# A change to a kernel

A Trainium2 kernel in Tile. Each change is traced through the code before it is run; then its result is given, and at the end why.

## The inputs

From the reference program:

~~~python
D_MODEL = 1024
BATCH = 1
SEQ = 1024
DEPTH = 1
MEM_LEN = 256
HG_HEADS = 8
HG_DK = 128
HG_DV = D_MODEL // HG_HEADS
HG_WIDTH = HG_HEADS * HG_DK
HG_VWIDTH = HG_HEADS * HG_DV
HG_CHUNK = 64
SWA_HEADS = 16
SWA_KV_HEADS = 2
SWA_HEAD_DIM = 64
SWA_GROUP = SWA_HEADS // SWA_KV_HEADS
SWA_WIDTH = SWA_HEADS * SWA_HEAD_DIM
SWA_KV_WIDTH = SWA_KV_HEADS * SWA_HEAD_DIM
SWA_WINDOW = 128
SWA_BLOCK = 128
MEM_HEADS = 4
MEM_HEAD_DIM = 256
MEM_WIDTH = MEM_HEADS * MEM_HEAD_DIM
N_BRANCHES = 3
NUM_BUCKETS = 32
MAX_DISTANCE = 128
D_FF = 4 * D_MODEL
LN_EPS = 1e-5
RMS_EPS = 1e-6
IN_SPLITS = (HG_WIDTH, HG_WIDTH, HG_VWIDTH, HG_VWIDTH, SWA_WIDTH, SWA_KV_WIDTH, SWA_KV_WIDTH, MEM_WIDTH, N_BRANCHES * D_MODEL)
IN_COLS = sum(IN_SPLITS)
kernel_name = "hybrid_hgrn2_swa_sink_memory_deepnorm"
_drawn_inputs = setup_inputs
def setup_inputs(seed: int = 0) -> dict:
    key = jax.random.key(seed)
    ks = jax.random.split(key, 18)
    beta = (8.0 * DEPTH) ** -0.25
    def nrm(k, shape, scale):
        return jax.random.normal(k, shape, jnp.float32) * scale
    return {
        "x": nrm(ks[0], (BATCH, SEQ, D_MODEL), 1.0),
        "mem": nrm(ks[1], (BATCH, MEM_LEN, D_MODEL), 1.0),
        "w_in": nrm(ks[2], (DEPTH, D_MODEL, IN_COLS), D_MODEL ** -0.5),
        "lb_logits": nrm(ks[3], (DEPTH + 1, HG_WIDTH), 0.1),
        "hg_norm_gain": 1.0 + nrm(ks[4], (DEPTH, HG_VWIDTH), 0.02),
        "swa_sinks": nrm(ks[5], (DEPTH, SWA_HEADS), 0.5),
        "rel_bias": nrm(ks[6], (NUM_BUCKETS, SWA_HEADS), 0.5),
        "w_mem_kv": nrm(ks[7], (DEPTH, D_MODEL, 2 * MEM_WIDTH), D_MODEL ** -0.5),
        "w_branch_hg": nrm(ks[8], (DEPTH, HG_VWIDTH, D_MODEL), HG_VWIDTH ** -0.5),
        "w_branch_swa": nrm(ks[9], (DEPTH, SWA_WIDTH, D_MODEL), SWA_WIDTH ** -0.5),
        "w_branch_mem": nrm(ks[10], (DEPTH, MEM_WIDTH, D_MODEL), MEM_WIDTH ** -0.5),
        "w_out": nrm(ks[11], (DEPTH, D_MODEL, D_MODEL), (D_MODEL ** -0.5) * beta),
        "ln1_g": 1.0 + nrm(ks[12], (DEPTH, D_MODEL), 0.02),
        "ln1_b": nrm(ks[13], (DEPTH, D_MODEL), 0.02),
        "w_up": nrm(ks[14], (DEPTH, D_MODEL, D_FF), D_MODEL ** -0.5),
        "w_down": nrm(ks[15], (DEPTH, D_FF, D_MODEL), (D_FF ** -0.5) * beta),
        "ln2_g": 1.0 + nrm(ks[16], (DEPTH, D_MODEL), 0.02),
        "ln2_b": nrm(ks[17], (DEPTH, D_MODEL), 0.02),
    }
def setup_inputs(seed=0):
    import zlib
    import numpy as np
    out = dict(_drawn_inputs(seed))
    spreads = {}
    factors = {'lb_logits': 3.799,
     'hg_norm_gain': 112.722,
     'swa_sinks': 200.0,
     'rel_bias': 22.088,
     'ln1_g': 2.775,
     'ln2_g': 23.324,
     'ln2_b': 23.481,
     'mem': 2.985,
     'w_mem_kv': 2.921,
     'w_branch_mem': 2.878,
     'ln1_b': 6.719,
     'w_branch_swa': 8.0}
    for name, (base, spread) in spreads.items():
        noise = np.random.default_rng([zlib.crc32(name.encode()), seed]).standard_normal(out[name].shape)
        drawn = base * np.exp(spread * noise) if base else spread * noise
        out[name] = __import__('jax').numpy.asarray(drawn.astype(out[name].dtype))
    for name, factor in factors.items():
        out[name] = (out[name] * factor).astype(out[name].dtype)
    return out
~~~

## The kernel

This version passes the check below. Parts that the changes do not touch are left out, as marked.

~~~python
import math
from contextlib import ExitStack
import concourse.bass as bass
import concourse.tile as tile
from concourse import mybir
from concourse._compat import with_exitstack
F32 = mybir.dt.float32
F32R = mybir.dt.float32r
I32 = mybir.dt.int32
AF = mybir.ActivationFunctionType
ALU = mybir.AluOpType
AX = mybir.AxisListType
P = 128
D = 1024
S = 1024
NK = D // P
TH = 512
NH = S // TH
NQ = TH // P
MEM = 256
NEG = -3.0e38
ALPHA = 2.0 ** 0.25
# ... lines 23 to 29 stand in the diff
    nc = tc.nc
    sb = ctx.enter_context(tc.tile_pool(name="sb", bufs=1))
    ps = ctx.enter_context(tc.tile_pool(name="ps", bufs=1, space=bass.MemoryType.PSUM))
    dr = ctx.enter_context(tc.tile_pool(name="dr", bufs=1, space=bass.MemoryType.DRAM))
    uid = [0]
    def nm(s):
        uid[0] += 1
        return f"{s}_{uid[0]}"
    BUFS = {"X": 2, "O": 2, "MG": 2, "BT": 2, "T": 4, "W": 4, "R": 4, "S": 2, "G": 4, "sm": 24}
    PB = {"z": 3, "s": 3, "t": 2}
    def st(tag, shape, dt=F32):
        return sb.tile(shape, dt, tag=tag, name=nm(tag), bufs=BUFS[tag])
    def const(name, shape, dt=F32):
        return sb.tile(shape, dt, tag="c_" + name, name=name, bufs=1)
    def pt(tag):
        return ps.tile([P, 512], F32, tag=tag, name=nm("p" + tag), bufs=PB[tag])
    def mm(o, l, r, start, stop, more=False):
        nc.tensor.matmul(o, lhsT=l, rhs=r, start=start, stop=stop, skip_group_check=more)
# ... lines 48 to 55 left out
    def split(hi, lo, src, lo_eng=None, hi_copy=None):
        (hi_copy or nc.scalar.copy)(hi, src)
        (lo_eng or nc.gpsimd).tensor_tensor(out=lo, in0=src, in1=f32(hi), op=ALU.subtract)
    def weight(src, lo_eng=None, hi_copy=None):
        raw = st("R", [P, 1024])
        nc.sync.dma_start(raw, src)
# ... lines 62 to 67 stand in the diff
        split(dst_hi, dst_lo, raw, lo_eng, hi_copy)
    def evict_split(hi, lo, src, scale=None):
        if scale is None:
            nc.scalar.copy(hi, src)
            nc.vector.tensor_tensor(out=lo, in0=src, in1=f32(hi), op=ALU.subtract)
        else:
            nc.scalar.activation(hi, src, AF.Copy, scale=scale)
            nc.vector.scalar_tensor_tensor(out=lo, in0=src, scalar=scale, in1=f32(hi), op0=ALU.mult,
                                           op1=ALU.subtract)
    def zt(src, xh, xl, o=None):
        w = weight(src)
        if o is None:
            o = pt("z")
        for k in range(NK):
            wh = w[:, 0, k * P:(k + 1) * P]
            wl = w[:, 1, k * P:(k + 1) * P]
            mm(o, wh, xh[:, k, :], k == 0, False)
            mm(o, wh, xl[:, k, :], False, False)
            mm(o, wl, xh[:, k, :], False, k == NK - 1)
        return o
    def zn(o, w, c, lh, ll):
        for n in range(4):
            ov = o[n // 2].rearrange("p (b c) -> p b c", b=2)[:, n % 2, :]
            ts = slice(n * P, (n + 1) * P)
            for k in range(4):
                rh, rl = w[:, 0, k * 256:(k + 1) * 256], w[:, 1, k * 256:(k + 1) * 256]
                mm(ov, lh[:, k, ts], rh, c == 0 and k == 0 and n % 2 == 0, False)
                mm(ov, lh[:, k, ts], rl, False, False)
                mm(ov, ll[:, k, ts], rh, False, c == 1 and n % 2 == 1 and k == 3)
    cst = const("cst", [P, 424])
    ident, causal, sinks = cst[:, 0:128], cst[:, 128:256], cst[:, 256:272]
# ... lines 99 to 105 stand in the diff
    nc.vector.memset(reset, 1.0)
    nc.vector.memset(reset.rearrange("p (c t) -> p c t", t=64)[:, :, 0:1], 0.0)
    at = const("at", [P, 4, P])
    nc.gpsimd.memset(at, 0.0)
    state = const("state", [P, 8, P])
    carry = const("carry", [P, 3, P], F32R)
    vv = const("vv", [P, 5, P])
    lb = const("lbv", [P, 8])
    c1 = const("c1", [P, 8])
    gainh = const("gainh", [P, 8])
    d_bias = dr.tile([16, 256], F32, name="d_bias")
    d_mkv = dr.tile([4, P, 1024], F32, name="d_mkv")
    d_h1 = dr.tile([8, P, 1024], F32, name="d_h1")
# ... lines 119 to 128 stand in the diff
    wraw = st("R", [P, 1024])
    mraw = st("MG", [P, 8, MEM])
    mraw = [mraw[:, 0:4], mraw[:, 4:8]]
    wfirst = st("W", [P, 2, 1024], F32R)
    for g in range(2):
        ws = slice(512 * g, 512 * g + 512)
        for u in range(2):
            us = slice(2 * u, 2 * u + 2)
            if u == 1:
                nc.sync.dma_start(wraw[:, ws], a["w_mk"][0][:, ws])
            nc.sync.dma_start(mraw[g][:, us], msrc[:, 4 * g + 2 * u:4 * g + 2 * u + 2, :])
# ... lines 140 to 146 stand in the diff
            w = wfirst if h == j == 0 else weight(a["w_mk"][2 * h + j], nc.vector)
            o = pt("z")
            for k in range(NK):
                wh = w[:, 0, k * P:(k + 1) * P]
                wl = w[:, 1, k * P:(k + 1) * P]
                xh, xl = mh[k // 4][:, k % 4, :], ml[k // 4][:, k % 4, :]
                mm(o[:, :MEM], wh, xh, k == 0, False)
                mm(o[:, :MEM], wh, xl, False, False)
                mm(o[:, :MEM], wl, xh, False, k == NK - 1)
            nc.scalar.copy(kv[:, j, :], o[:, :MEM])
        o = pt("s")
        ov = o.rearrange("p (b c) -> p b c", b=2)
        for c in range(2):
            w = weight(a["w_mv"][2 * h + c], nc.gpsimd if c and h else nc.vector)
            for b in range(2):
                for k in range(4):
# ... lines 163 to 166 left out
                    mm(ov[:, b, :], lh, rh, c == 0 and b == 0 and k == 0, False)
                    mm(ov[:, b, :], lh, rl, False, False)
                    mm(ov[:, b, :], ll, rh, False, c == 1 and b == 1 and k == 3)
        nc.vector.tensor_copy(kv[:, 2:4, :], ov)
        nc.sync.dma_start(d_mkv[h], kv.rearrange("p a b -> p (a b)"))
        if h == 0:
            nc.sync.dma_start(bcon, a["bcon"])
            nc.sync.dma_start(cst, a["cst"])
        if h == 2:
            pb = pt("t")
            mm(pb[:16, :256], bcon[:, 0:16], bcon[:, 16:272], True, True)
# ... lines 178 to 187 stand in the diff
    nc.vector.tensor_tensor(out=t2, in0=lbl[:, 1, :], in1=t0, op=ALU.subtract)
    nc.scalar.activation(t1, t1, AF.Exp)
    nc.scalar.activation(t2, t2, AF.Exp)
    nc.vector.tensor_tensor(out=t3, in0=t1, in1=t2, op=ALU.add)
    nc.vector.reciprocal(t3, t3)
    nc.vector.tensor_tensor(out=lb, in0=t1, in1=t3, op=ALU.mult)
# ... lines 194 to 199 stand in the diff
        pr = st("S", [P, 4, P])
        pm = strict.bitcast(I32).unsqueeze(1).broadcast_to([P, 2, P])
        def scores():
            mx, sm_, dn = small(4), small(4), small(4)
            ovs = [pt("s").rearrange("p (t s) -> p t s", t=2) for _ in range(2)]
            if first:
                for i in range(2):
                    nc.vector.memset(ovs[i][:, :, 0:P], NEG)
            for t in range(2):
                qs, ks = slice(n * P, (n + 1) * P), slice(n * P + s0, n * P + 256)
                for i in range(2):
                    mm(ovs[i][:, t, s0:], q[:, t, i, qs], kk[:, i, ks], True, False)
# ... lines 212 to 214 left out
            for i in range(2):
                nc.vector.copy_predicated(ovs[i][:, :, P:], pm, ovs[i][:, :, 0:P])
                for t in range(2):
                    j = 2 * t + i
                    jj = 4 * tp + j
                    nc.vector.tensor_tensor_reduce(
                        out=pr[:, j, :], in0=ovs[i][:, t, P:], in1=bt[:, jj, ::-1],
                        scale=1.0, scalar=sinks[:, jj:jj + 1], op0=ALU.add, op1=ALU.max,
                        accum_out=mx[:, j:j + 1])
            nc.vector.tensor_tensor(out=dn, in0=sinks[:, 4 * tp:4 * tp + 4], in1=mx, op=ALU.subtract)
            nc.vector.tensor_scalar(out=mx, in0=mx, scalar1=-1.0, scalar2=None, op0=ALU.mult)
            for j in range(4):
                nc.scalar.activation(pr[:, j, :], pr[:, j, :], AF.Exp, bias=mx[:, j:j + 1],
                                     accum_out=sm_[:, j:j + 1])
# ... lines 229 to 237 stand in the diff
                for t in range(2):
                    c = (i * 2 + t) * P
                    nc.tensor.transpose(o[:, c:c + P], pr[:, 2 * t + i, :], ident)
            nc.vector.tensor_tensor(out=px[:, 1, :].rearrange("p (j q) -> p j q", q=P),
                                    in0=o.rearrange("p (j q) -> p j q", q=P),
                                    in1=causal.unsqueeze(1).broadcast_to([P, 4, P]), op=ALU.mult)
# ... lines 244 to 253 stand in the diff
        bt = st("BT", [P, 16, P])
        nc.sync.dma_start(bt, bass.AP(tensor=d_bias[:].tensor, offset=d_bias[:].offset,
                                      ap=[[1, P], [256, 16], [1, P]]))
        kk = st("T", [P, 3, 640], F32R)
        if hf:
            nc.gpsimd.tensor_copy(kk[:, :, 0:128], f32(carry))
            nc.gpsimd.tensor_copy(vv[:, 0, :], vv[:, 4, :])
        o = zt(a["w_skv"][0], *x)
        for i in range(2):
            r, r2 = slice(64 * i, 64 * i + 64), slice(64 - 64 * i, 128 - 64 * i)
            nc.scalar.copy(kk[r, i, 128:640], o[r])
            nc.vector.tensor_copy(kk[r2, i, 128:640], o[r])
            nc.vector.tensor_tensor(out=kk[r, 2, 128:640], in0=o[r], in1=f32(kk[r, i, 128:640]), op=ALU.subtract)
# ... lines 267 to 271 left out
        def z_sq(q, tp, t):
            o = zt(a["w_sq"][2 * tp + t], *x)
            for i in range(2):
                r, r2 = slice(64 * i, 64 * i + 64), slice(64 - 64 * i, 128 - 64 * i)
                nc.scalar.activation(q[r, t, i, :], o[r], AF.Copy, scale=0.125)
                nc.vector.scalar_tensor_tensor(out=q[r2, t, i, :], in0=o[r], scalar=0.125, in1=f32(q[r, t, i, :]),
                                               op0=ALU.mult, op1=ALU.subtract)
        def z_gate(m):
            o = zt(a["w_gate"][8 + m], *x)
            nc.scalar.activation(merged[m // 4][:, m % 4, :], o, AF.Tanh, scale=0.5)
        q = st("T", [P, 2, 2, TH], F32R)
        z_sq(q, 0, 0)
        tv = pt("t")
        for n in range(NQ):
            nc.tensor.transpose(tv[:, n * P:(n + 1) * P], vt[:, n * P:(n + 1) * P], ident)
        nc.scalar.copy(vv[:, 1:5, :], tv.rearrange("p (n c) -> p n c", c=P))
        z_sq(q, 0, 1)
        while deferred:
            deferred.pop(0)()
# ... lines 291 to 330 stand in the diff
        t = mg if th is None else th
        nc.vector.scalar_tensor_tensor(out=t, in0=t, scalar=1.0, in1=o, op0=ALU.add, op1=ALU.mult)
        if th is not None:
            nc.gpsimd.tensor_tensor(out=mg, in0=mg, in1=th, op=ALU.add)
        return mg
    def mem_q(h, x):
        q = st("T", [P, 2, 2, TH], F32R)
        def z(t):
            o = zt(a["w_mq"][2 * h + t], *x)
            evict_split(q[:, t, 0, :], q[:, t, 1, :], o, 0.0625)
        return q, z
    def mem_head(h, q, oh, ol):
        wkv = weight(d_mkv[h])
# ... lines 344 to 346 left out
        def scores():
            for qp in range(2):
                pr = prs[qp]
# ... lines 350 to 352 left out
                for i in range(2):
                    n = 2 * qp + i
                    cs = slice(n * P, (n + 1) * P)
# ... lines 356 to 366 left out
        def rest():
            px = [st("BT", [P, 2, TH], F32R) for _ in range(2)]
            for qp in range(2):
                o = pt("t")
                ov = o.rearrange("p (b q) -> p b q", b=2)
                for b in range(2):
                    for i in range(2):
                        nc.tensor.transpose(ov[:, b, i * P:(i + 1) * P], prs[qp][:, i, b * P:(b + 1) * P], ident)
                cs = slice(2 * qp * P, (2 * qp + 2) * P)
                evict_split(px[0][:, :, cs], px[1][:, :, cs], ov)
            for t in range(2):
                o = pt("s")
                steps = [(b, vl, pl) for b in range(2) for vl, pl in ((0, 0), (0, 1), (1, 0))]
                for e, (b, vl, pl) in enumerate(steps):
# ... lines 381 to 397 stand in the diff
            for hh in range(4):
                nc.vector.tensor_tensor_scan(out=gg[:, hh, :], data0=reset, data1=gg[:, hh, :], initial=0.0,
                                             op0=ALU.mult, op1=ALU.add)
            nc.scalar.activation(el, gg.rearrange("p h (c t) -> p h c t", t=64)[:, :, :, 63], AF.Exp)
# ... lines 402 to 408 stand in the diff
        wk = st("BT", [P, 4, TH])
        qm, kt, sp, os_ = (wk[:, e, :] for e in range(4))
        sp = sp.rearrange("p (n d) -> p n d", d=P)
        osv = os_.rearrange("p (n d) -> p n d", d=P)
        km = fk[:, hh, :]
        box = {}
        def z_q():
            zq = zt(a["w_hq"][h], *x)
            nc.scalar.activation(qm, gg[:, hh, :], AF.Exp)
# ... lines 418 to 429 stand in the diff
                nc.tensor.transpose(ko[:, n * P:(n + 1) * P], km[:, n * P:(n + 1) * P], ident)
            nc.scalar.copy(kt, ko)
            ao = pt("s")
            for n in range(4):
                cs = slice(n * P, (n + 1) * P)
                mm(ao[:, cs], km[:, cs], qm[:, cs], True, True)
            nc.vector.copy_predicated(at, causal.bitcast(I32).unsqueeze(1).broadcast_to([P, 4, P]),
                                      ao.rearrange("p (n c) -> p n c", n=4))
            ko = pt("s")
            for n in range(4):
                mm(ko[:, n * P:(n + 1) * P], kt[:, n * P:(n + 1) * P], v[:, n, vs], True, True)
            am4 = small(4)
            nc.vector.tensor_tensor(out=am4[:, 0:3], in0=el[:, hh, 1:7:2], in1=el[:, hh, 2:8:2], op=ALU.mult)
            if hf:
                nc.vector.tensor_scalar(out=sp[:, 0, :], in0=state[:, h, :], scalar1=el[:, hh, 0:1],
                                        scalar2=None, op0=ALU.mult)
            for n in range(3 if hf else 4):
                dst = sp[:, n + 1, :] if n < 3 else state[:, h, :]
                sc = am4[:, n:n + 1] if n < 3 else el[:, hh, 7:8]
                if n == 0 and not hf:
                    nc.vector.tensor_scalar(out=dst, in0=ko[:, 0:P], scalar1=sc, scalar2=None, op0=ALU.mult)
                else:
                    nc.vector.tensor_tensor(out=dst, in0=ko[:, n * P:(n + 1) * P], in1=sp[:, n, :], op=ALU.add)
                    nc.vector.tensor_scalar(out=dst, in0=dst, scalar1=sc, scalar2=None, op0=ALU.mult)
        def outp():
            oo = pt("s")
            for n in range(4):
                mm(oo[:, n * P:(n + 1) * P], at[:, n, :], v[:, n, vs], n == 0, False)
# ... lines 458 to 463 stand in the diff
            rr = rsqrt(nc, small, ss, 1.0 / P, RMS_EPS, mhalf, 4)
            nc.vector.tensor_tensor(out=osv, in0=oo.rearrange("p (n d) -> p n d", d=P),
                                    in1=rr.unsqueeze(2).broadcast_to([P, 4, P]), op=ALU.mult)
        def last():
            to = pt("t")
            for n in range(4):
                nc.tensor.transpose(to[:, n * P:(n + 1) * P], os_[:, n * P:(n + 1) * P], ident)
            sg = box["sg"]
# ... lines 472 to 478 stand in the diff
        q0 = []
        def first_q(t):
            if not q0:
                q0.extend(mem_q(0, x))
            q0[1](t)
        ob_ = swa_phase(hf, x, merged, [lambda: first_q(0), lambda: first_q(1)])
        for m in range(8):
            proj("w_b1", m, ob_, merged)
# ... lines 487 to 493 stand in the diff
            if h < 3:
                q, zq = mem_q(h + 1, x)
# ... lines 496 to 542 stand in the diff
                mhi.append(st("BT", [P, 4, TH], F32R))
                mlo.append(st("T", [P, 4, TH], F32R))
            split(mhi[m // 4][:, m % 4, :], mlo[m // 4][:, m % 4, :], mg)
            if m == 5:
                nx = (st("X", [P, NK, TH], F32R), st("X", [P, NK, TH], F32R))
                nsrc = d_h1t if hf else xsrc[:, :, TH:2 * TH]
            if m >= 6:
                load_x(nsrc, m - 6, nx, nc.vector)
        x = nx
        if hf == 0:
            r = st("O", [P, 4, D])
# ... lines 554 to 561 left out
        for f in range(2):
            oo = [pt("ssst"[n] if f == 0 else "zzzt"[n]) for n in range(4)]
            cols = slice(f * 512, (f + 1) * 512)
# ... lines 565 to 581 left out
        def flip_h1(n, rb, hf=hf):
# ... lines 583 to 593 left out
            left = st("R", [P, 8, P])
            nc.sync.dma_start(left, d_h1t[:, :, ts])
            right = st("R", [P, 8, P])
            for g in range(2):
# ... lines 598 to 601 left out
                nc.scalar.copy(right[:, 4 * g:4 * g + 4, :], o.rearrange("p (k t) -> p k t", k=4))
            b11, b21, b12, b22 = left[:, 0:4], left[:, 4:8], right[:, 0:4], right[:, 4:8]
            def part(j, src, eng):
                hi, lo = xs[j]
                split(hi[:, :, ts], lo[:, :, ts], src, eng)
            part(3, b22, nc.vector)
            nc.vector.tensor_tensor(out=b11, in0=b12, in1=b11, op=ALU.subtract)
            part(5, b11, nc.gpsimd)
            nc.vector.tensor_tensor(out=b12, in0=b22, in1=b12, op=ALU.subtract)
            part(7, b12, nc.vector)
            nc.vector.tensor_tensor(out=b22, in0=b22, in1=b11, op=ALU.subtract)
            part(6, b22, nc.gpsimd)
# ... lines 614 to 625 stand in the diff
            nc.sync.dma_start(d_h1[4 * hf + n], rb)
# ... lines 627 to 663 stand in the diff
        nc.sync.dma_start(d_p1[i], s1)
        d = pt("s")
        prod(d, w1, 1, 2)
        c11 = st("G", [P, TH])
        add(c11, d, s1)
# ... lines 669 to 690 stand in the diff
        add(r1[:, H], r1[:, H], r0[:, L], ALU.subtract)
        w4 = st("W", [P, 2, 1024], F32R)
        split(w4[:, 0, L], w4[:, 1, L], r1[:, H], nc.vector)
        add(r0[:, H], r0[:, H], r1[:, H], ALU.subtract)
        w3 = halves(r0, nc.gpsimd)
        o = pt("z")
        if i >= EARLY:
            prod(o, w1, 0, 1)
            s1 = snap(o)
        if late[0]:
            late[0]()
        if i >= EARLY:
# ... lines 703 to 708 left out
        s2 = snap(o) if i >= EARLY else plus(o, p1)
# ... lines 710 to 712 left out
        s3 = snap(o) if i >= EARLY else plus(o, p1)
# ... lines 714 to 716 left out
        b_ = pt("t")
# ... lines 718 to 721 left out
        def rest(i=i, f=f, w3=w3, b_=b_, s2=s2):
            prod(b_, w3, 1, 3, False)
            add(f[:, 2, :], b_, s2)
            act2(f[:, 2, :])
            g = [st("S", [P, 2, TH]) for _ in range(2)]
            add(g[0][:, 0, :], f[:, 0, :], f[:, 2, :], ALU.subtract)
            nc.sync.dma_start(d_ff[i, 7], g[0][:, 0, :])
            if i >= NFF - 2:
                nc.sync.dma_start(d_ff[i, 0], f[:, 2, :])
            add(f[:, 2, :], f[:, 2, :], f[:, 3, :])
            nc.sync.dma_start(d_ff[i, 5], f[:, 2, :])
            add(g[0][:, 1, :], f[:, 3, :], g[0][:, 0, :], ALU.subtract)
            nc.sync.dma_start(d_ff[i, 6], g[0][:, 1, :])
            add(g[1][:, 0, :], f[:, 1, :], g[0][:, 1, :], ALU.subtract)
            nc.sync.dma_start(d_ff[i, 3], g[1][:, 0, :])
        late[0] = rest
# ... lines 738 to 747 left out
    def wd_raw(c):
        src = a["w_down"][4 * c:4 * c + 4].rearrange("(j m) p d -> m p j d", m=2)
# ... lines 750 to 757 left out
    def operands(c, j, wsrc):
        raw = st("R", [P, 2, TH])
# ... lines 760 to 793 left out
    for c in range(NC - 1):
        m0, m1 = wd_raw(c)
        b11, b12, b21, b22 = m0[:, :, 0], m0[:, :, 1], m1[:, :, 0], m1[:, :, 1]
# ... lines 797 to 828 left out
    for j in range(2):
        for m in range(2):
            i = NFF - 2 + j
            raw = st("R", [P, 2, TH])
# ... lines 833 to 840 left out
    for b in (4, 5, 6, 7, 0, 1, 2, 3):
# ... lines 842 to 844 left out
        for ch in range(2):
            cs = slice(ch * TH, (ch + 1) * TH)
# ... lines 847 to 856 left out
        layer_norm(nc, small, parts, bn[:, 0:2, :], lng, lnb, LN_EPS, mhalf,
                   lambda cs, v, b=b: nc.sync.dma_start(outv[b][:, cs], v), b != 3)
# ... lines 859 to 881 left out
        for v, cs in parts:
# ... lines 883 to 890 left out
    for v, cs in parts:
# ... lines 892 to 898 left out
def layout(inputs):
# ... lines 900 to 908 left out
    hq, hfw, hi, hg, sq, sk, sv, mq, gl = (win[:, cuts[i]:cuts[i + 1]] for i in range(9))
# ... lines 910 to 967 left out
~~~

## The check

Each version is built for the chip and then run in the instruction-level simulator with its race detector on. The run must end, and the outputs must be finite and agree with the reference within bounds. A version can fail by a data race, a semaphore race, a deadlock, NaN or inf, wrong values, a read of memory that it has not written, or a refusal by the build. The simulator fills memory that was never written with NaN and refuses most reads of bytes that still belong to an earlier tile. Tile gives a tile its slot at its first write; tiles of one tag take their slots in the order in which the code first writes them, while other ready work may be reordered; a deadlock over slots is found when the kernel is built. The race detector takes semaphore waits and drains, with what follows from them, as order. Queue order serves between TensorE's matmuls and transposes, except in the row-tile case below; on another engine it does not order a compute instruction's write after an earlier compute instruction's read, whatever the distance. It also counts as data races, when nothing orders them, two engines on one PSUM bank and 32-partition quadrant, reads included; two matmuls from different row tiles of one tiling mode into one bank and quadrant; and two Pool instructions in which different Q7 cores both read or both write the same 16 partitions, the cores being counted from each operand's start partition. A wait on an engine's compute instruction covers its earlier compute instructions. Most reads of SBUF or PSUM bytes last written under another tensor's name are refused, padding included.

## Change 1, to the kernel above

~~~diff
--- before.py
+++ after.py
@@ -23,7 +23,8 @@
 LN_EPS = 1e-5
 RMS_EPS = 1e-6
 NFF = 4096 // 256
-EARLY = 8
+EARLY = 10
+EARLY_Z = 12
 HEAD_ORDER = [8 * i + 2 * tp + t for tp in range(4) for t in range(2) for i in range(2)]
 @with_exitstack
 def hybrid_layer(ctx: ExitStack, tc: tile.TileContext, a: dict, out: bass.AP):
@@ -62,6 +63,10 @@
         w = st("W", [P, 2, 1024], F32R)
         split(w[:, 0, :], w[:, 1, :], raw, lo_eng or lo_engine(), hi_copy)
         return w
+    def load_here(hi, lo, src, lo_eng=None):
+        raw = st("R", [P, 1024]).rearrange("p (k t) -> p k t", t=src.shape[-1])
+        nc.sync.dma_start(raw, src)
+        split(hi, lo, raw, lo_eng)
     def load_split(dst_hi, dst_lo, src, n, lo_eng=None, hi_copy=None):
         raw = st("R", [P, 1024]).rearrange("p (k t) -> p k t", t=n)
         nc.sync.dma_start(raw, src)
@@ -99,7 +104,7 @@
     lbl = cst[:, 272:288].rearrange("p (r h) -> p r h", r=2)
     gain = cst[:, 288:296]
     strict = cst[:, 296:424]
-    bcon = st("MG", [P, 2048])[:32, :272]
+    bcon = st("G", [P, TH])[:32, :272]
     mhalf = const("mhalf", [P, 8])
     nc.vector.memset(mhalf, -0.5)
     reset = const("reset", [P, 512])
@@ -119,10 +124,12 @@
     d_ff = dr.tile([NFF, 8, P, TH], F32, name="d_ff")
     d_p1 = dr.tile([EARLY, P, TH], F32, name="d_p1")
     d_h1t = dr.tile([P, NK, TH], F32, name="d_h1t")
+    d_z = dr.tile([16, 4, P, TH], F32, name="d_z")
+    d_g1 = dr.tile([EARLY_Z, P, TH], F32, name="d_g1")
     xsrc = a["xT"].rearrange("(k p) t -> p k t", p=P)
     msrc = a["memT"].rearrange("(k p) t -> p k t", p=P)
-    mh = [st("T", [P, 4, MEM], F32R) for _ in range(2)]
-    ml = [st("T", [P, 4, MEM], F32R) for _ in range(2)]
+    mh, ml = (st("T", [P, 2, 4, MEM], F32R) for _ in range(2))
+    mh, ml = [mh[:, 0], mh[:, 1]], [ml[:, 0], ml[:, 1]]
     def load_x(src, g, dst, lo_eng):
         load_split(dst[0][:, 2 * g:2 * g + 2, :], dst[1][:, 2 * g:2 * g + 2, :], src[:, 2 * g:2 * g + 2, :], TH,
                    lo_eng)
@@ -140,7 +147,43 @@
             split(mh[g][:, us], ml[g][:, us], mraw[g][:, us], nc.vector)
             if u == 1:
                 split(wfirst[:, 0, ws], wfirst[:, 1, ws], wraw[:, ws], nc.vector, nc.vector.tensor_copy)
-    x = (st("X", [P, NK, TH], F32R), st("X", [P, NK, TH], F32R))
+    xs = {}
+    def operand_tiles():
+        for j, tag in ((3, "O"), (5, "O")):
+            t = st(tag, [P, 2, 4, TH], F32R)
+            xs[j] = (t[:, 0], t[:, 1])
+        for j, tag in ((6, "MG"), (7, "BT"), (4, "T")):
+            xs[j] = tuple(st(tag, [P, 4, TH], F32R) for _ in range(2))
+    def operand_left():
+        t = (st("X", [P, NK, TH], F32R), st("X", [P, NK, TH], F32R))
+        xs[1] = (t[0][:, 0:4], t[1][:, 0:4])
+        xs[2] = (t[0][:, 4:8], t[1][:, 4:8])
+        return t
+    def combine(left, right, part, eng):
+        b11, b21, b12, b22 = left[0], left[1], right[0], right[1]
+        part(3, b22, 0)
+        eng.tensor_tensor(out=b11, in0=b12, in1=b11, op=ALU.subtract)
+        part(5, b11, 1)
+        eng.tensor_tensor(out=b12, in0=b22, in1=b12, op=ALU.subtract)
+        part(7, b12, 0)
+        eng.tensor_tensor(out=b22, in0=b22, in1=b11, op=ALU.subtract)
+        part(6, b22, 1)
+        eng.tensor_tensor(out=b21, in0=b21, in1=b22, op=ALU.subtract)
+        part(4, b21, 0)
+    x = operand_left()
+    operand_tiles()
+    def x_left(k):
+        v = slice(k, k + 5, 4)
+        load_here(x[0][:, v, :], x[1][:, v, :], xsrc[:, v, 0:TH], nc.vector)
+    def x_rest(k):
+        t = []
+        for hv in (slice(0, TH), slice(TH, S)):
+            raw = st("R", [P, 2, TH])
+            nc.sync.dma_start(raw, xsrc[:, k:k + 5:4, hv])
+            t.append((raw[:, 0], raw[:, 1]))
+        def part(j, src, e):
+            split(xs[j][0][:, k], xs[j][1][:, k], src, nc.gpsimd if e else nc.vector)
+        combine(t[0], t[1], part, nc.vector)
     for h in range(4):
         kv = st("S", [P, 4, MEM])
         for j in range(2):
@@ -178,10 +221,7 @@
             ext = st("G", [P, 512])
             nc.vector.tensor_copy(ext[:16, :256], pb[:16, :256])
             nc.scalar.dma_start(d_bias, ext[:16, :256])
-        if h < 3:
-            load_x(xsrc[:, :, 0:TH], h, x, nc.vector)
-            if h == 2:
-                load_x(xsrc[:, :, 0:TH], 3, x, nc.vector)
+        x_left(h)
     t0, t1, t2, t3 = small(8), small(8), small(8), small(8)
     nc.vector.tensor_tensor(out=t0, in0=lbl[:, 0, :], in1=lbl[:, 1, :], op=ALU.max)
     nc.vector.tensor_tensor(out=t1, in0=lbl[:, 0, :], in1=t0, op=ALU.subtract)
@@ -194,6 +234,152 @@
     nc.vector.tensor_scalar(out=c1, in0=lb, scalar1=-0.5, scalar2=0.5, op0=ALU.mult, op1=ALU.add)
     nc.vector.tensor_scalar(out=gainh, in0=gain, scalar1=0.5, scalar2=None, op0=ALU.mult)
     deferred = []
+    L, H = slice(0, TH), slice(TH, 2 * TH)
+    def prod(o, w, g, j, start=True):
+        hi, lo = xs[j]
+        for k in range(4):
+            c = g * TH + k * P
+            wh, wl = w[:, 0, c:c + P], w[:, 1, c:c + P]
+            mm(o, wh, hi[:, k, :], start and k == 0, False, not start)
+            mm(o, wh, lo[:, k, :], False, False, not start)
+            mm(o, wl, hi[:, k, :], False, k == 3, not start)
+    def snap(o, t=None):
+        if t is None:
+            t = st("G", [P, TH])
+        nc.scalar.copy(t, o)
+        return t
+    def add(o, a_, b_, op=ALU.add):
+        nc.vector.tensor_tensor(out=o, in0=a_, in1=b_, op=op)
+    def plus(o, v):
+        t = st("G", [P, TH])
+        add(t, o, v)
+        return t
+    def load_raw(src):
+        t = st("R", [P, 1024])
+        nc.sync.dma_start(t, src)
+        return t
+    def halves(t, eng):
+        w = st("W", [P, 2, 1024], F32R)
+        split(w[:, 0, :], w[:, 1, :], t, eng)
+        return w
+    def copy_out(o):
+        t = st("G", [P, TH])
+        nc.vector.tensor_copy(t, o)
+        return t
+    late = [None]
+    def finish_late():
+        if late[0]:
+            late[0]()
+            late[0] = None
+    def two(src, keep, emit):
+        w1 = halves(load_raw(src), nc.gpsimd)
+        o = pt("z")
+        prod(o, w1, 0, 1)
+        finish_late()
+        s1 = keep(o)
+        d = pt("s")
+        prod(d, w1, 1, 2)
+        emit(0, d, s1)
+        return o
+    def prepare(src0, src1, first):
+        r0 = load_raw(src0)
+        w1 = halves(r0, nc.gpsimd) if first else None
+        r1 = load_raw(src1)
+        def sub(o, a_, b_, op=ALU.subtract):
+            nc.gpsimd.tensor_tensor(out=o, in0=a_, in1=b_, op=op)
+        sub(r0[:, L], r0[:, L], r1[:, L])
+        sub(r1[:, L], r1[:, L], r1[:, H], ALU.add)
+        w2 = halves(r1, nc.gpsimd)
+        sub(r1[:, H], r1[:, H], r0[:, L])
+        w4 = st("W", [P, 2, 1024], F32R)
+        split(w4[:, 0, L], w4[:, 1, L], r1[:, H], nc.vector)
+        sub(r0[:, H], r0[:, H], r1[:, H])
+        return w1, w2, w4, halves(r0, nc.gpsimd)
+    def run(ws, p1, held, emit):
+        w1, w2, w4, w3 = ws
+        o = held or pt("z")
+        if w1 is not None:
+            prod(o, w1, 0, 1)
+            s1 = copy_out(o)
+        finish_late()
+        if w1 is not None:
+            d = pt("s")
+            prod(d, w1, 1, 2)
+            emit(0, d, s1)
+        prod(o, w4, 0, 6, p1 is not None)
+        s2 = copy_out(o) if p1 is None else plus(o, p1)
+        c = pt("s")
+        prod(c, w2, 1, 4)
+        prod(o, w3, 0, 7, False)
+        s3 = copy_out(o) if p1 is None else plus(o, p1)
+        emit(1, c, s3)
+        b_ = pt("t")
+        prod(b_, w2, 0, 5)
+        emit(3, b_, s3)
+        def rest():
+            prod(b_, w3, 1, 3, False)
+            emit(2, b_, s2)
+        late[0] = rest
+    zrows = [("w_gate", 0), ("w_gate", 16), ("w_hf", 0), ("w_hg", 0)]
+    def zsrc(i):
+        name, base = zrows[i // 4]
+        m = base + 2 * (i % 4)
+        return a[name][m], a[name][m + 1]
+    def forget(f, h):
+        nc.vector.tensor_scalar(out=f, in0=f, scalar1=1.0, scalar2=c1[:, h:h + 1], op0=ALU.add, op1=ALU.mult)
+        nc.vector.tensor_scalar(out=f, in0=f, scalar1=lb[:, h:h + 1], scalar2=None, op0=ALU.add)
+    def z_emit(i):
+        box = []
+        def emit(b, o, s_):
+            if not box:
+                box.append(st("T", [P, 4, TH]))
+            f = box[0][:, b, :]
+            add(f, o, s_)
+            if i < 12:
+                nc.scalar.activation(f, f, AF.Tanh, scale=0.5)
+            else:
+                th = st("G", [P, TH])
+                nc.scalar.activation(th, f, AF.Tanh, scale=0.5)
+                nc.vector.scalar_tensor_tensor(out=f, in0=th, scalar=1.0, in1=f, op0=ALU.add, op1=ALU.mult)
+            if 8 <= i < 12:
+                forget(f, 2 * (i - 8) + b % 2)
+            nc.sync.dma_start(d_z[i, b], f)
+        return emit
+    def z_keep(i):
+        def keep(o):
+            t = copy_out(o)
+            nc.sync.dma_start(d_g1[i], t)
+            return t
+        return keep
+    def z_p1(i):
+        def load():
+            t = st("G", [P, TH])
+            nc.sync.dma_start(t, d_g1[i])
+            return t
+        return load
+    def z_first(i):
+        def emit(b, o, s_):
+            t = st("G", [P, TH])
+            add(t, o, s_)
+            nc.scalar.activation(t, t, AF.Tanh, scale=0.5)
+            if i >= 8:
+                forget(t, 2 * (i - 8) + b % 2)
+            nc.sync.dma_start(d_z[i, b], t)
+        return emit
+    for i in range(EARLY_Z):
+        two(zsrc(i)[0], z_keep(i), z_first(i))
+        if i in (2, 4, 6, 8):
+            x_rest(i // 2 - 1)
+    for i in range(16):
+        ws = prepare(*zsrc(i), i >= EARLY_Z)
+        run(ws, z_p1(i)() if i < EARLY_Z else None, None, z_emit(i))
+    finish_late()
+    def zload(t, grp, m, hf):
+        nc.sync.dma_start(t, d_z[4 * grp + m // 2, 2 * hf + m % 2])
+    def zgate(grp, m, hf):
+        t = st("G", [P, TH])
+        zload(t, grp, m, hf)
+        return t
     def swa_unit(hf, tp, n, q, kk, bt, px, ob):
         first = hf == 0 and n == 0
         s0 = 128 if first else 0
@@ -229,9 +415,7 @@
             nc.scalar.activation(dn, dn, AF.Exp)
             nc.vector.tensor_tensor(out=dn, in0=dn, in1=sm_, op=ALU.add)
             nc.vector.reciprocal(dn, dn)
-            for j in range(4):
-                nc.vector.tensor_scalar(out=pr[:, j, :], in0=pr[:, j, :], scalar1=dn[:, j:j + 1],
-                                        scalar2=None, op0=ALU.mult)
+            nc.vector.tensor_tensor(out=pr, in0=pr, in1=dn.unsqueeze(2).broadcast_to([P, 4, P]), op=ALU.mult)
         def flip():
             o = pt("t")
             for i in range(2):
@@ -244,10 +428,13 @@
             if not first:
                 nc.vector.tensor_tensor(out=px[:, 0, :], in0=o, in1=px[:, 1, :], op=ALU.subtract)
         def pv():
+            if not ob:
+                ob.append(pt("s"))
+            oq = ob[0].rearrange("p (n x) -> p n x", n=2)
             for s_ in ([1] if first else [0, 1]):
                 for i in range(2):
                     cs = slice(64 * i, 64 * i + 64)
-                    mm(ob[cs, n % 2, :], vv[:, n + s_, cs], px[:, s_, i * 256:(i + 1) * 256], s_ == 0 or first,
+                    mm(oq[cs, n % 2, :], vv[:, n + s_, cs], px[:, s_, i * 256:(i + 1) * 256], s_ == 0 or first,
                        s_ == 1)
         return scores, flip, pv
     def swa_phase(hf, x, merged, fill_last):
@@ -291,40 +478,40 @@
         oh = st("O", [P, NK, TH], F32R)
         ol = st("O", [P, NK, TH], F32R)
         pxa = st("T", [P, 2, 2, TH])
-        pend = None
+        units = []
+        def finish_unit(u):
+            tp, n, fl, pv, ob = units[u]
+            pv()
+            if n % 2:
+                cols = slice((n - 1) * P, (n + 1) * P)
+                src = ob[0].rearrange("p (n t q) -> p t n q", n=2, t=2)
+                for t in range(2):
+                    evict_split(oh[:, 2 * tp + t, cols].rearrange("p (n q) -> p n q", n=2),
+                                ol[:, 2 * tp + t, cols].rearrange("p (n q) -> p n q", n=2), src[:, t])
         for tp in range(4):
             if tp < 3:
                 qn = st("T", [P, 2, 2, TH], F32R)
                 fill = [lambda: z_sq(qn, tp + 1, 0), lambda: z_gate(2 * tp), lambda: z_sq(qn, tp + 1, 1),
                         lambda: z_gate(2 * tp + 1)]
             else:
-                fill = [lambda: z_gate(6), lambda: z_gate(7)] + fill_last
+                fill = fill_last + [lambda: z_gate(6), lambda: z_gate(7)]
             for n in range(4):
-                if n % 2 == 0:
-                    ob = pt("s")
-                sc, fl, pv = swa_unit(hf, tp, n, q, kk, bt, pxa[:, n % 2], ob.rearrange("p (n x) -> p n x", n=2))
+                u = 4 * tp + n
+                box = units[u - 1][4] if n % 2 else []
+                sc, fl, pv = swa_unit(hf, tp, n, q, kk, bt, pxa[:, n % 2], box)
+                units.append((tp, n, fl, pv, box))
                 sc()
-                if pend:
-                    pend()
                 fill[n]()
-                fl()
-                def pend(pv=pv, n=n, tp=tp, ob=ob):
-                    pv()
-                    if n % 2:
-                        cols = slice((n - 1) * P, (n + 1) * P)
-                        src = ob.rearrange("p (n t q) -> p t n q", n=2, t=2)
-                        for t in range(2):
-                            evict_split(oh[:, 2 * tp + t, cols].rearrange("p (n q) -> p n q", n=2),
-                                        ol[:, 2 * tp + t, cols].rearrange("p (n q) -> p n q", n=2), src[:, t])
+                if u:
+                    units[u - 1][2]()
+                if u > 1:
+                    finish_unit(u - 2)
             if tp < 3:
                 q = qn
-        pend()
+        finish_unit(14)
+        units[15][2]()
+        finish_unit(15)
         return oh, ol
-    def gate(br, m, x):
-        o = zt(a["w_gate"][8 * br + m], *x)
-        th = st("G", [P, TH])
-        nc.scalar.activation(th, o, AF.Tanh, scale=0.5)
-        return th
     def proj(wname, m, oo, merged, th=None):
         mg = merged[m // 4][:, m % 4, :]
         o = zt(a[wname][m], *oo)
@@ -381,17 +568,12 @@
                     mm(o, mv[vl][:, b, t * P:(t + 1) * P], px[pl][:, b, :], e == 0, e == len(steps) - 1)
                 evict_split(oh[:, 2 * h + t, :], ol[:, 2 * h + t, :], o)
         return scores, rest
-    def hg_gates(b4, x):
+    def hg_gates(b4, hf):
         fk = st("T", [P, 4, TH])
         gg = st("T", [P, 4, TH])
         el = sb.tile([P, 4, 8], F32, tag="el", name=nm("el"), bufs=2)
-        def one(hh):
-            h = 4 * b4 + hh
-            o = zt(a["w_hf"][h], *x)
-            f = fk[:, hh, :]
-            nc.scalar.activation(f, o, AF.Tanh, scale=0.5)
-            nc.vector.tensor_scalar(out=f, in0=f, scalar1=1.0, scalar2=c1[:, h:h + 1], op0=ALU.add, op1=ALU.mult)
-            nc.vector.tensor_scalar(out=f, in0=f, scalar1=lb[:, h:h + 1], scalar2=None, op0=ALU.add)
+        for hh in range(4):
+            zload(fk[:, hh, :], 2, 4 * b4 + hh, hf)
         def finish():
             nc.scalar.activation(gg, fk, AF.Ln)
             nc.vector.tensor_scalar(out=fk, in0=fk, scalar1=-1.0, scalar2=1.0, op0=ALU.mult, op1=ALU.add)
@@ -402,7 +584,7 @@
             gp = gg.rearrange("p h (c u t) -> p (h c) u t", u=2, t=64)
             nc.vector.tensor_tensor(out=gp[:, :, 0, :], in0=gp[:, :, 0, :],
                                     in1=gp[:, :, 0, 63:64].broadcast_to([P, 16, 64]), op=ALU.subtract)
-        return fk, gg, el, one, finish
+        return fk, gg, el, finish
     def hg_head(hf, h, fk, gg, el, x, v, oh, ol):
         hh = h % 4
         vs = slice((h % 2) * P, (h % 2 + 1) * P)
@@ -418,12 +600,6 @@
             nc.vector.tensor_tensor(out=qm, in0=zq, in1=qm, op=ALU.mult)
             nc.scalar.activation(gg[:, hh, :], gg[:, hh, :], AF.Exp, scale=-1.0)
             nc.vector.tensor_tensor(out=km, in0=km, in1=gg[:, hh, :], op=ALU.mult)
-        def z_g():
-            zg = zt(a["w_hg"][h], *x)
-            sg = st("G", [P, TH])
-            nc.scalar.activation(sg, zg, AF.Tanh, scale=0.5)
-            nc.vector.scalar_tensor_tensor(out=sg, in0=sg, scalar=1.0, in1=zg, op0=ALU.add, op1=ALU.mult)
-            box["sg"] = sg
         def mid():
             ko = pt("t")
             for n in range(4):
@@ -458,6 +634,7 @@
             for n in range(0 if hf else 1, 4):
                 cs = slice(n * P, (n + 1) * P)
                 mm(oo[:, cs], qm[:, cs], sp[:, n, :], False, n == 3)
+            box["sg"] = zgate(3, h, hf)
             ss = small(4)
             for n in range(4):
                 nc.scalar.activation(osv[:, n, :], oo[:, n * P:(n + 1) * P], AF.Square, accum_out=ss[:, n:n + 1])
@@ -472,7 +649,7 @@
             nc.vector.scalar_tensor_tensor(out=sg, in0=to, scalar=gainh[:, h:h + 1], in1=sg, op0=ALU.mult,
                                            op1=ALU.mult)
             split(oh[:, h, :], ol[:, h, :], sg, nc.vector)
-        return z_q, z_g, mid, outp, last
+        return z_q, mid, outp, last
     outv = out.rearrange("(b p) d -> b p d", p=P)
     for hf in range(NH):
         merged = [st("MG", [P, 4, TH]) for _ in range(2)]
@@ -487,7 +664,17 @@
         oh = st("O", [P, NK, TH], F32R)
         ol = st("O", [P, NK, TH], F32R)
         q = q0[0]
-        ths = []
+        def zv(g):
+            vo = [pt("z"), pt("z")]
+            for c in range(2):
+                w = weight(a["w_hi"][2 * g + c])
+                zn(vo, w, c, x[0][:, 4 * c:4 * c + 4, :], x[1][:, 4 * c:4 * c + 4, :])
+            def keep():
+                v = st("S", [P, 4, 256])
+                for n2 in range(2):
+                    nc.scalar.copy(v[:, 2 * n2:2 * n2 + 2, :], vo[n2].rearrange("p (b c) -> p b c", b=2))
+                return v
+            return keep
         for h in range(4):
             sc, rest = mem_head(h, q, oh, ol)
             sc()
@@ -496,47 +683,40 @@
                 zq(0)
                 zq(1)
             else:
-                ths = [gate(2, 0, x), gate(2, 1, x)]
+                keep = zv(0)
             rest()
+        v = keep()
+        hgs = [hg_gates(0, hf)]
+        hgs[0][3]()
         for m in range(8):
-            if m < 6:
-                ths.append(gate(2, m + 2, x))
-            proj("w_b2", m, (oh, ol), merged, ths[m])
+            proj("w_b2", m, (oh, ol), merged, zgate(1, m, hf))
         oh = st("O", [P, NK, TH], F32R)
         ol = st("O", [P, NK, TH], F32R)
-        prev = None
+        heads = []
+        nxt = {0: v}
         for h in range(8):
-            if h % 4 == 0:
-                fk, gg, el, one, finish = hg_gates(h // 4, x)
-                for hh in range(4):
-                    one(hh)
-                finish()
-            if h % 2 == 0:
-                v = st("S", [P, 4, 256])
-                vo = [pt("z"), pt("z")]
-                for c in range(2):
-                    w = weight(a["w_hi"][h + c])
-                    zn(vo, w, c, x[0][:, 4 * c:4 * c + 4, :], x[1][:, 4 * c:4 * c + 4, :])
-                for n2 in range(2):
-                    nc.scalar.copy(v[:, 2 * n2:2 * n2 + 2, :], vo[n2].rearrange("p (b c) -> p b c", b=2))
-            z_q, z_g, mid, outp, last = hg_head(hf, h, fk, gg, el, x, v, oh, ol)
-            z_q()
-            if prev:
-                prev[0]()
-            z_g()
-            mid()
-            if prev:
-                prev[1]()
-            prev = (outp, last)
-        ths = [gate(0, 0, x)]
-        prev[0]()
-        ths.append(gate(0, 1, x))
-        prev[1]()
+            if h == 0:
+                heads.append(hg_head(hf, 0, *hgs[0][:3], x, v, oh, ol))
+                heads[0][0]()
+            if h == 2:
+                hgs.append(hg_gates(1, hf))
+                hgs[1][3]()
+            if h:
+                heads[h - 1][2]()
+            heads[h][1]()
+            if h % 2 == 0 and h < 6:
+                v = zv(h // 2 + 1)()
+                nxt[h // 2 + 1] = v
+            if h:
+                heads[h - 1][3]()
+            if h < 7:
+                heads.append(hg_head(hf, h + 1, *hgs[(h + 1) // 4][:3], x, nxt[(h + 1) // 2], oh, ol))
+                heads[h + 1][0]()
+        heads[7][2]()
+        heads[7][3]()
         mhi = mlo = None
         for m in range(8):
-            if m < 6:
-                ths.append(gate(0, m + 2, x))
-            mg = proj("w_b0", m, (oh, ol), merged, ths[m])
+            mg = proj("w_b0", m, (oh, ol), merged, zgate(0, m, hf))
             if m % 4 == 0:
                 if m == 0:
                     mhi, mlo = [], []
@@ -614,12 +794,9 @@
             nc.vector.tensor_tensor(out=b21, in0=b21, in1=b22, op=ALU.subtract)
             part(4, b21, nc.vector)
         if hf == 1:
-            xs = {1: (nx[0][:, 0:4], nx[1][:, 0:4]), 2: (nx[0][:, 4:8], nx[1][:, 4:8])}
-            for j, tag in ((3, "O"), (5, "O")):
-                t = st(tag, [P, 2, 4, TH], F32R)
-                xs[j] = (t[:, 0], t[:, 1])
-            for j, tag in ((6, "MG"), (7, "BT"), (4, "T")):
-                xs[j] = tuple(st(tag, [P, 4, TH], F32R) for _ in range(2))
+            xs[1] = (nx[0][:, 0:4], nx[1][:, 0:4])
+            xs[2] = (nx[0][:, 4:8], nx[1][:, 4:8])
+            operand_tiles()
         for n in range(4):
             rb = r[n // 2][:, n % 2, :]
             layer_norm(nc, small, rb, bn[n][:, 0:2, :], lng, lnb, 4.0 * LN_EPS, mhalf, None, hf == 0 or n < 2)
@@ -627,37 +804,11 @@
             deferred.append(lambda n=n, rb=rb: flip_h1(n, rb))
     def psum(k):
         return pt("zstzszst"[k % 8])
-    def prod(o, w, g, j, start=True):
-        hi, lo = xs[j]
-        for k in range(4):
-            c = g * TH + k * P
-            wh, wl = w[:, 0, c:c + P], w[:, 1, c:c + P]
-            mm(o, wh, hi[:, k, :], start and k == 0, False, not start)
-            mm(o, wh, lo[:, k, :], False, False, not start)
-            mm(o, wl, hi[:, k, :], False, k == 3, not start)
-    def snap(o):
-        t = st("G", [P, TH])
-        nc.scalar.copy(t, o)
-        return t
-    def add(o, a_, b_, op=ALU.add):
-        nc.vector.tensor_tensor(out=o, in0=a_, in1=b_, op=op)
-    def plus(o, v):
-        t = st("G", [P, TH])
-        add(t, o, v)
-        return t
     def act2(t):
         nc.scalar.activation(t, t, AF.Relu)
         nc.scalar.activation(t, t, AF.Square)
-    def load_raw(m):
-        t = st("R", [P, 1024])
-        nc.sync.dma_start(t, a["w_up"][m])
-        return t
-    def halves(t, eng):
-        w = st("W", [P, 2, 1024], F32R)
-        split(w[:, 0, :], w[:, 1, :], t, eng)
-        return w
     def first_two(i):
-        w1 = halves(load_raw(2 * i), nc.gpsimd)
+        w1 = halves(load_raw(a["w_up"][2 * i]), nc.gpsimd)
         o = pt("z")
         prod(o, w1, 0, 1)
         s1 = snap(o)
@@ -669,22 +820,20 @@
         act2(c11)
         nc.sync.dma_start(d_ff[i, 1], c11)
     for i in range(EARLY):
-        if i in (3, 4):
+        first_two(i)
+        if i % 2 and i < 8:
             deferred.pop(0)()
-            deferred.pop(0)()
-        first_two(i)
     late = [None]
-    L, H = slice(0, TH), slice(TH, 2 * TH)
     for i in range(NFF):
         f = st("T", [P, 4, TH])
-        r0 = load_raw(2 * i)
+        r0 = load_raw(a["w_up"][2 * i])
         if i < EARLY:
             p1 = st("G", [P, TH])
             nc.sync.dma_start(p1, d_p1[i])
             nc.sync.dma_start(f[:, 0, :], d_ff[i, 1])
         else:
             w1 = halves(r0, nc.gpsimd)
-        r1 = load_raw(2 * i + 1)
+        r1 = load_raw(a["w_up"][2 * i + 1])
         add(r0[:, L], r0[:, L], r1[:, L], ALU.subtract)
         add(r1[:, L], r1[:, L], r1[:, H])
         w2 = halves(r1, nc.gpsimd)
~~~

### Trace

1. Hunks in order.
- `EARLY` goes 8 to 10; `EARLY_Z = 12` is new.
- `load_here` is new (tag R).
- `bcon` moves from MG to G.
- `d_z` and `d_g1` are new in DRAM.
- `mh`, `ml` become two T tiles instead of four.
- `xs`, `operand_tiles`, `operand_left`, `combine`, `x_left`, `x_rest` (X, O, MG, BT, T, R).
- The x load goes through `x_left`.
- A projection phase (`two`, `prepare`, `run`) writes `d_z` (W, R, G, T; PSUM z, s, t).
- `swa_unit`: one broadcast multiply; lazy `ob`.
- `swa_phase`: a two-deep unit pipeline; `fill` order at tp=3.
- `gate` and `z_g` are removed; `hg_gates`, `hg_head` and the main loop read `d_z`; `zv` is new.
- FFN: helpers moved, `deferred` popped at i=1,3,5,7.

2. Shapes. T holds 4·512 = 2048 words; `[P, 2, 4, MEM]` is also 2048. G holds 512 words and `bcon` uses 272. O takes `[P, 2, 4, TH]` = 4096 words, equal to `[P, NK, TH]`. No tag grows and no constant is added, so SBUF does not grow. `slice(k, k + 5, 4)` picks k and k+4; at k=3 it ends at 8 = NK, inside bounds.

3. Who writes x? `x_left(h)` for h=0..3 writes rows h and h+4 of both X tiles, so all eight are written before `two`. xs[1] is rows 0–3, xs[2] rows 4–7. `x_rest` runs after i=2,4,6,8 with k=0,1,2,3, so every column of xs[3..7] is written before the first `run`. `two` reads only xs[1] and xs[2].

4. Is the algebra right? With r0=(A11,A12), r1=(A21,A22): r0L=A11−A21, r1L=A21+A22, r1H=A22−A11+A21, r0H=A12−r1H. `w2` is split before r1H is overwritten, so it holds (A21+A22, A22). Operands: xs5=B12−B11, xs7=B22−B12, xs6=B22−xs5, xs4=B21−xs6. `s2` = A11B11 + r1H·xs6; `s3` adds (A11−A21)·xs7. emit(1) adds A22·xs4 and gives C21; emit(3) adds (A21+A22)·xs5 and gives C22; emit(2) gives C12; emit(0) gives C11. So b = 2·half + row, which is what `d_z[4 * grp + m // 2, 2 * hf + m % 2]` reads.

5. Does i<12 lose the first product? `prod(o, w4, 0, 6, p1 is not None)` starts a fresh group, then `plus(o, p1)` adds A11B11 from `d_g1[i]`. Later `prod(o, w3, 0, 7, False)` accumulates in the same bank without a new start, so the written bits stay set. For i≥12 `start` is False and A11B11 is already in o. Every (i,b) of `d_z` is written: b=0 by `z_first` for i<12, by `emit(0)` otherwise. Box column 0 is unwritten for i<12, and never read.

6. Transforms. Rows 0–3 are gate branch 0, 4–7 branch 2 (base 16), 8–11 forget, 12–15 `w_hg`. `forget` uses h = 2(i−8)+b%2; `lb` and `c1` are computed before this phase. The `w_hg` rows store (tanh+1)·z, as the deleted `z_g` did.

7. Pool legality. `sub` in `prepare` has only SBUF operands, starting at partition 0. The Trainium skill's GPSIMD page warns that consecutive Pool instructions are no barrier between cores; here each core reads and writes its own 16 partitions, and Tile sees the in-place dependencies.

8. Do W slots deadlock? For i≥13 four new W tiles meet the previous `w3`. New w1, w2, w4 take slots freed by the previous w1, w2, w4. New w3 waits for the previous `rest`, which `finish_late` issues on PE after `prod(o, w1, 0, 1)` and before any product with new w3. That product needs new w1 and one of three z banks only. For i<12 there are three new tiles plus the old w3, four in all. No cycle.

9. G, T, s, t in `run`. G live at once: previous s2 and p1 (s1 for i≥12), then s2, s3 and one or two th; each is released by its add or its multiply, so four serve. T: xs4 holds two, and boxes alternate in the two that `mh`/`ml` leave; box i−1 ends in `finish_late`, before box i's first write at emit(0) or emit(1). `b_` (t) is finished before the next one. MG: xs6's second tile waits for `mraw`, long read by then.

10. SWA pipeline. Step u runs sc(u), fill, flip(u−1), pv(u−2).
- `pr` (S, 2 slots): pr(u+1) needs pr(u−1), flipped in step u.
- `pxa[:, n % 2]`: flip(u−1) writes half (u−1)%2 while pv(u−2) reads the other; the half is overwritten in step u+1, after that pv.
- s (3 banks): two score banks plus `ob`, taken at pv of an even unit and evicted one step later, before the next even pv.
- Tail: step 15 does flip(14), pv(13); then pv(14), flip(15), pv(15). All 16 are evicted.

The box of an odd unit is that of the preceding even one. Does a start at n%2=1 clear bits still needed? The even half's group is already complete, so only finished bits go.

11. T at tp=3: kk, pxa, q3 and `first_q`'s tile. The fourth takes q2's slot, last read by sc(11), before fill at u=12. pxa's first write follows the first qn write; kk, q, qn, pxa still make four. The fill lambdas are called in their own tp iteration, so late binding of `qn` is harmless.

12. HG loop. `zv(0)` holds two z banks across `rest()`, whose printed PSUM uses are t and s. v0 is first written after `rest`. v2 is written at h=2 after outp(1), the last reader of v0; v3 at h=4 after outp(3). Head h+1 uses `nxt[(h + 1) // 2]`: head 2 reads nxt[1], set at h=0; head 4 nxt[2], set at h=2. wk (BT, 2): z_q(h+1) follows last(h−1). fk/gg for b4=1 make four T tiles with the first pair. `at` is overwritten in mid(h) after outp(h−1) has read it. Tuple indices 0..3 match `z_q, mid, outp, last`.

13. `dn.unsqueeze(2).broadcast_to([P, 4, P])` multiplies pr[:, j] by dn[:, j], as the removed loop did, and mirrors the form used on `rr`.

14. FFN. `d_p1` has EARLY rows. The four second-half flips pop at i=1,3,5,7, before the main loop reads xs[3..7]; `first_two` needs xs[1] and xs[2] only, and those are `nx`. `xs` is one dict, refilled at hf=1 after all projection reads. `late` is rebound once the earlier one is None. The `i >= NFF - 2` store of block 0 is untouched.

15. Weighing. Accuracy: forget gates and gates now come through the seven-product scheme, with a few times more fp32 rounding, followed by Ln, scan and Exp; the hi/lo splits keep products near fp32 and the scheme is exact algebra. The bounds themselves are not printed. The riskiest new access is the W slot of new `w3` against the deferred `rest`, closed by `finish_late()` standing after only `prod(o, w1, 0, 1)`. Builder handling of the stepped slice `k:k + 5:4` is a small residual. The forecast is a pass.

Verdict before the run: it passes the check (chance of passing: 82 in 100).

### Result

The version passed the check.

## Why change 1 passed

A near version produced NaN or inf:

~~~text
NonfiniteError: dt.float32@T_753_5742_set+1536:[[2048, 128], [1, 512]]_acted has 24606 nonfinite elements, 37.5457763671875%
~~~

From that version to this one:

~~~diff
--- before.py
+++ after.py
@@ -687,6 +687,6 @@
             rest()
         v = keep()
-        fk, gg, el, finish = hg_gates(0, hf)
-        finish()
+        hgs = [hg_gates(0, hf)]
+        hgs[0][3]()
         for m in range(8):
             proj("w_b2", m, (oh, ol), merged, zgate(1, m, hf))
@@ -697,9 +697,9 @@
         for h in range(8):
             if h == 0:
-                heads.append(hg_head(hf, 0, fk, gg, el, x, v, oh, ol))
+                heads.append(hg_head(hf, 0, *hgs[0][:3], x, v, oh, ol))
                 heads[0][0]()
             if h == 2:
-                fk, gg, el, finish = hg_gates(1, hf)
-                finish()
+                hgs.append(hg_gates(1, hf))
+                hgs[1][3]()
             if h:
                 heads[h - 1][2]()
@@ -711,5 +711,5 @@
                 heads[h - 1][3]()
             if h < 7:
-                heads.append(hg_head(hf, h + 1, fk, gg, el, x, nxt[(h + 1) // 2], oh, ol))
+                heads.append(hg_head(hf, h + 1, *hgs[(h + 1) // 4][:3], x, nxt[(h + 1) // 2], oh, ol))
                 heads[h + 1][0]()
         heads[7][2]()
~~~

The easiest place to break was head 3. At h=2 the loop runs `hgs.append(hg_gates(1, hf))`, and only at the end of that trip builds head 3. `*hgs[(h + 1) // 4][:3]` gives 3 // 4 = 0, so head 3 keeps the first group's `fk`, `gg` and `el`; heads 4 to 7 get the second.

The near version rebound `fk, gg, el, finish = hg_gates(1, hf)` at h=2 and then passed the rebound names to head 3. Heads 3 and 7 both have `hh = h % 4` equal to 3, so both used column 3 of the second group. `z_q` is destructive: it rewrites `gg[:, hh, :]` as an Exp with `scale=-1.0` and multiplies `km` in place. Head 7 therefore took Exp of values already exponentiated.

The message fits: offset 1536 is 3·512, a 512-wide column of a 2048-word T tile, the shape of `fk` and `gg`. Overflow from the second exponentiation is the likely source; the message does not name the instruction, and `qm` itself lies in BT. The rule comes from the code: one in-place use per gate column.

The remaining risks close as traced: `finish_late()` frees the old `w3`, and `d_z` is written in every block that is read.

On a chip. No chip run of this version is shown, and a pass in the simulator leaves that open.

The trace in hindsight. Steps 4, 5, 8 and 10 closed the main risks: the product algebra, the `d_g1` restart, the W slots and the unit pipeline. Step 12 walked the head loop and checked `v`, `wk`, `at` and the tuple indices, but of the gate groups it checked only that `fk` and `gg` make four T tiles. It did not test which `hgs` entry head 3 receives after the second group is made at h=2, the point where the near version failed.

The result settles step 15's two doubts, the stepped slice `slice(k, k + 5, 4)` and the accuracy of the seven-product gates, for this check's build and inputs only. The estimate of "a few times more fp32 rounding" was a guess, and the bounds are not printed.

To carry over. When a software-pipelined loop builds the next head one trip early and loads a new gate group before its first user, check the group index of each head still to be built from the old group. Where the head rewrites its gate column in place, check that no column serves two heads.
